# A change to a kernel

A Trainium2 kernel in raw Bass. Each change is traced through the code before it is run; then its result is given, and at the end why.

## The inputs

From the reference program:

~~~python
D_MODEL = 1024
BATCH = 1
SEQ = 128
DEPTH = 4
DEC_BATCH = 1
DEC_SEQ = 128
PAST_LEN = 128
GRID_W = 64
N_MIXERS = 3
N_A = (DEPTH + 2) // 3
N_B = (DEPTH + 1) // 3
N_C = DEPTH // 3
NORM_EPS = 1e-6
D_FF = 256 * ((8 * D_MODEL // 3 + 255) // 256)
FFN_CONV = 3
ML_D_IN = 2 * D_MODEL
ML_HEADS = 4
ML_DK = ML_D_IN // (2 * ML_HEADS)
ML_DV = ML_D_IN // ML_HEADS
ML_CONV = 3
ML_CHUNK = 128
HEAD_DIM = 64
SWA_HEADS = D_MODEL // HEAD_DIM
SWA_KV = SWA_HEADS // 4
SWA_WINDOW = 128
Q_BLOCK = 128
ROPE_BASE = 10000.0
NA_HEADS = D_MODEL // HEAD_DIM
NA_KH = 8
NA_KW = 16
NEG_INF = -1e30
kernel_name = 'hybrid_mlstm_swa_natten_diffusion_step'
~~~

The reference program's inputs, by name, type and shape:

~~~text
x_prompt: float32 [1, 128, 1024]
x_sample: float32 [1, 128, 1024]
state_mlstm_C: float32 [1, 2, 2, 4, 256, 512]
state_mlstm_n: float32 [1, 2, 2, 4, 256]
state_mlstm_m: float32 [1, 2, 2, 4]
cache_swa_k: float32 [1, 1, 4, 128, 64]
cache_swa_v: float32 [1, 1, 4, 128, 64]
cache_na_k: float32 [1, 1, 16, 128, 64]
cache_na_v: float32 [1, 1, 16, 128, 64]
c: float32 [1, 1024]
c_ctx: float32 [1024]
ada_w: float32 [4, 1024, 6144]
ada_b: float32 [4, 6144]
norm_w: float32 [4, 2, 1024]
final_norm_w: float32 [1024]
ffn_w_up: float32 [4, 1024, 5632]
ffn_conv_w: float32 [4, 3, 5632]
ffn_conv_b: float32 [4, 5632]
ffn_w_down: float32 [4, 2816, 1024]
ml_w_up: float32 [2, 1024, 4096]
ml_conv_w: float32 [2, 3, 2048]
ml_conv_b: float32 [2, 2048]
ml_w_qk: float32 [2, 2048, 2048]
ml_w_v: float32 [2, 2048, 2048]
ml_w_gate: float32 [2, 2048, 16]
ml_b_gate: float32 [2, 16]
ml_norm_w: float32 [2, 2048]
ml_skip: float32 [2, 2048]
ml_w_down: float32 [2, 2048, 1024]
swa_w_qkv: float32 [1, 1024, 1536]
swa_sink: float32 [1, 16]
swa_w_o: float32 [1, 1024, 1024]
na_w_qkv: float32 [1, 1024, 3072]
na_rpb: float32 [1, 16, 15, 31]
na_w_o: float32 [1, 1024, 1024]
~~~

## The kernel

This version passes the check below. Parts that the changes do not touch are left out, as marked.

~~~python
import math
import numpy as np
import concourse.bass as bass
import concourse.mybir as mybir
F32 = mybir.dt.float32
F32R = mybir.dt.float32r
ALU = mybir.AluOpType
ACT = mybir.ActivationFunctionType
AX_X = mybir.AxisListType.X
P = 128
D = 1024
DEPTH = 4
T = 128
NS = 2
TOK = NS * T
KD = D // P
# ... lines 17 to 21 left out
MH = 4
DK = DIN // (2 * MH)
DV = DIN // MH
HD = 64
NH = D // HD
# ... lines 27 to 29 left out
TILE = 2048
HALF = TILE // 2
RAW = 4
# ... lines 33 to 35 left out
ADA_TILES = 24
ADA_PHASE = 8
ADA_M = 32
ADA_N = 512
SHIFT1, SCALE1, GATE1, GATE2, SHIFT2, SCALE2 = range(6)
MOD_SOURCE = [0, 1, 2, 5, 3, 4]
# ... lines 42 to 48 stand in the diff
    COL[_name] = _at
# ... lines 50 to 64 stand in the diff
        order.append(tiles[0])
        fill(sum(NORM_FILL.get(q, NO_FILL)))
        order.extend(tiles[1:])
    fill(ADA_PHASE)
    for i in range(DEPTH):
        if MIXER[i] == "mlstm":
            stage([("ml_x", i, t) for t in range(8)], 2 * i)
# ... lines 72 to 78 stand in the diff
            z = [("ml_z", i, t) for t in range(8)]
            order += [z[0], ("ml_C", i, 0)]
            for h in range(MH):
                order.append(z[max(1, 2 * h)])
                fill(HEAD_FILL[i][h])
                if h:
                    order.append(z[2 * h + 1])
                if h + 1 < MH:
# ... lines 87 to 111 left out
        for j in range(2, NJ):
            order += up[2 * j:2 * j + 2]
            if i + 1 < DEPTH:
                fill(FFN_FILL.get(j, 0))
        order += [("ffn_down", i, t) for t in range(11)]
    assert next(adas, None) is None
    return order
ORDER = stream_order()
# ... lines 120 to 127 stand in the diff
    if nk == KD and u < 4 * nk:
        half, rest = divmod(u, 2 * nk)
# ... lines 130 to 135 left out
def units(w, t):
    out = []
    for u in range(16 * t, 16 * t + 16):
        pair, k, rest = unit(u, w.shape[0] // P)
        o = 2 * pair + rest
        out.append(w[k * P:(k + 1) * P, o * P:(o + 1) * P])
    return np.concatenate(out, 1)
def host_tile(tile, w):
    kind, i = tile[0], tile[1]
    j = ML_INDEX.get(i, 0)
    if kind == "ada":
# ... lines 147 to 152 stand in the diff
        return chunked(w["ml_w_up"][j], 0, 8, DIN + 256 * tile[2], 256)
    if kind == "ml_qk":
        return chunked(w["ml_w_qk"][j], 8 * tile[3], 8, 256 * tile[2], 256)
    if kind == "ml_v":
        return chunked(w["ml_w_v"][j], 2 * tile[3], 2, 1024 * tile[2], 1024)
    if kind == "ml_C":
# ... lines 159 to 174 left out
def columns(v):
    return np.asarray(v).reshape(-1, P).T
def host_arrays(w):
# ... lines 178 to 182 left out
    def put(name, a, rows=P):
        a = np.asarray(a, f)
        small[:rows, COL[name]:COL[name] + a.shape[1]] = a
# ... lines 186 to 204 left out
    put("ml_norm_w", columns(w["ml_norm_w"]))
    put("ml_skip", columns(w["ml_skip"]))
    put("n0", columns(w["state_mlstm_n"][0]))
    for j in range(2):
        small[0:MH, COL["m0"] + j] = w["state_mlstm_m"][0, j, 0]
        small[32:32 + MH, COL["m0"] + j] = w["state_mlstm_m"][0, j, 1]
        small[0:16, COL["b_gate"] + j] = w["ml_b_gate"][j]
# ... lines 212 to 217 stand in the diff
    dr = (dq // 64)[None, :] - (dq // 64)[:, None] + 7
    dc = np.clip((dq % 64)[None, :] - (dq % 64)[:, None], -15, 15) + 15
# ... lines 220 to 225 stand in the diff
        "w_gate": np.stack([chunked(w["ml_w_gate"][j], 0, KI, 0, 16) for j in range(2)]),
        "rpb": np.ascontiguousarray(rpb.transpose(1, 0, 2)).reshape(T, NH * T),
        "swa_cache": np.concatenate([np.repeat(w[n][0, 0].transpose(1, 0, 2), 2, axis=1).reshape(T, 2 * KV * HD)
                                     for n in ("cache_swa_k", "cache_swa_v")], 1),
        "na_cache": np.concatenate([w["cache_na_k"][0, 0].transpose(1, 0, 2).reshape(T, D),
                                    w["cache_na_v"][0, 0].transpose(1, 0, 2).reshape(T, D)], 1),
# ... lines 232 to 236 left out
def build(nc, io):
    base = (nc.sbuf_base + 63) // 64 * 64
    KB = 1024
    def sb(name, cols, dt, at, rows=P):
        return nc.alloc_sbuf_tensor_at(name, [rows, cols], dt, offset=base + at)
    raw = [sb(f"raw{r}", TILE, F32, 8 * KB * r) for r in range(RAW)]
# ... lines 243 to 246 left out
    rA, rB, rX, rT, rW = 88 * KB, 120 * KB, 152 * KB, 168 * KB, 184 * KB
# ... lines 248 to 253 left out
    XCS = sb("XCS", KI * TOK, F32, rX)
# ... lines 255 to 268 left out
    hf = [sb(f"hf{b}", 2 * TOK, F32, rT + 8 * KB + 2 * KB * b) for b in range(2)]
    sqa = sb("sqa", 2 * TOK, F32, rT + 8 * KB)
    sq = [sb(f"sq{b}", 2 * TOK, F32, rT + 12 * KB + 2 * KB * b) for b in range(2)]
    wg_raw = sb("wg_raw", KI * 16, F32, rT)
    wg_hi = sb("wg_hi", KI * 16, F32R, rT + 1 * KB)
    wg_lo = sb("wg_lo", KI * 16, F32R, rT + 2 * KB)
    Q = sb("Q", KD * TOK, F32, rT)
# ... lines 276 to 283 stand in the diff
                      for o, name in enumerate(("tg", "tv", "sg", "gt")))
    up = [sb(f"up{b}", 2 * TOK, F32, rW + 2 * KB * b) for b in range(3)]
    G = sb("G", 4 * NJ * TOK, F32R, rA)
    qrow = sb("qrow", NS * D, F32, rA)
    krow = sb("krow", NS * D, F32, rA + 8 * KB)
    vrow = sb("vrow", NS * D, F32, rA + 16 * KB)
    rope_t = sb("rope_t", 512, F32, rA + 28 * KB)
# ... lines 291 to 302 left out
    def small_sb(name, cols, dt=F32, rows=P):
        nonlocal at
        t = sb(name, cols, dt, at, rows)
        at += (cols * 4 + 63) // 64 * 64
        return t
    small = small_sb("small", NSMALL)
    ada_b = small_sb("ada_b", 3 * ADA_N)
    mod_b = small_sb("mod_b", ADA_N)
    coef_a = small_sb("coef_a", KD * NS)
    coef_b = small_sb("coef_b", KD * NS)
    coef_g = [small_sb(f"coef_g{v}", KD * NS) for v in range(2)]
    cond = small_sb("cond", KD * NS)
    cond_wide = small_sb("cond_wide", KD * ADA_M)
    rstd = small_sb("rstd", NS)
    half_pow = small_sb("half_pow", NS)
    var = small_sb("var", NS)
# ... lines 319 to 324 stand in the diff
    m_out = small_sb("m_out", 1)
    n_out = small_sb("n_out", 2 * DK)
    last_e = small_sb("last_e", 2 * MH)
    nsink = small_sb("nsink", NH)
    mx = small_sb("mx", 4)
    nm = small_sb("nm", 4)
    sums = small_sb("sums", 4)
# ... lines 332 to 335 left out
    two = [nc.alloc_psum_tensor(f"ps{b}", [P, 1024], F32) for b in range(4)]
    ps = [two[b // 2][:, 512 * (b % 2):512 * (b % 2) + 512] for b in range(8)]
    ACC, UP, ADA_PS, MISC = ps[0:4], ps[4:6], ps[6], ps[7]
# ... lines 339 to 341 left out
    def sc(name, k=0, n=1, rows=P, r0=0):
        return small[r0:r0 + rows, COL[name] + k:COL[name] + k + n]
    ident = small[:, COL["ident"]:COL["ident"] + P]
    def v3(ap, b):
        return ap.rearrange("p (a b) -> p a b", b=b)
    def halves(u):
        return UPS[u % 3][:, :].rearrange("p (b e t) -> p b e t", e=2, t=TOK)
# ... lines 349 to 355 stand in the diff
        wg_landed wg_hi_done wg_done gates_mm g16_done rows_landed row_dve row_act c_mm
        qk_evac qk_sum st_mm st_evac v_evac_a v_evac_d
# ... lines 358 to 364 left out
    S = {n: nc.alloc_semaphore(n) for n in names}
    raw_landed = [S[f"raw{r}"] for r in range(RAW)]
    def landed(eng, n):
        eng.wait_ge(raw_landed[n % RAW], 16 * (n // RAW + 1))
# ... lines 369 to 405 left out
    class Link:
        def __init__(self, eng, name):
            self.eng, self.sem, self.n = eng, S[name], 0
        def __call__(self, ins):
            ins.then_inc(self.sem, 1)
            self.n += 1
        def wait(self):
            self.eng.wait_ge(self.sem, self.n)
    with nc.Block() as block:
        @block.sync
        def _(sp):
            for n in range(RAW):
                sp.dma_start(raw[n][:, :], io["stream"][n]).then_inc(raw_landed[n], 16)
            for n in range(RAW, NT):
# ... lines 420 to 425 stand in the diff
            sp.wait_ge(S["yrow_a"], 2)
            sp.dma_start(io["y_prompt"][0, :, 0:512], yrow[:, 0:512]).then_inc(S["y_landed"], 16)
            sp.wait_ge(S["yrow_d"], 2)
            sp.dma_start(io["y_prompt"][0, :, 512:D], yrow[:, 512:D]).then_inc(S["y_landed"], 16)
            sp.wait_ge(S["yrow_d"], 4)
            sp.dma_start(io["y_sample"][0, :, 512:D], yrow[:, D + 512:2 * D]).then_inc(S["y_landed"], 16)
        @block.tensor
        def _(pe):
# ... lines 434 to 547 left out
                        mm = pe.matmul(out, w_lo, x_hi, start=False, stop=en, skip_group_check=True)
                    mm.then_inc(S["half_used"], 1)
# ... lines 550 to 557 stand in the diff
                                   raw[r % RAW][:, j * ADA_N:(j + 1) * ADA_N], start=k == 0, stop=k == ADA_PHASE - 1,
                                   skip_group_check=True)
                mm.then_inc(S["ada_used"], 1)
            adas = iter(ADAS)
            def fill(count):
                for _ in range(count):
# ... lines 564 to 570 stand in the diff
            def col(t, k, s=None):
                o = k * TOK + (0 if s is None else s * T)
# ... lines 573 to 612 left out
            def mlstm(i):
# ... lines 614 to 629 left out
                pe.wait_ge(S["xc_lo"], 2 + 8 * (j + 1))
                n0 = INDEX["ml_qk", i, 0, 0]
                for t in range(16):
# ... lines 633 to 640 stand in the diff
                        h, s = hs // 2, hs % 2
                        for c in range(2):
# ... lines 643 to 675 left out
                for h in range(MH):
                    values(i, j, h)
                    if i == 0 or h + 1 < MH:
                        state(j, h)
# ... lines 680 to 689 stand in the diff
                def ready(half):
                    if half < 4:
# ... lines 692 to 743 left out
            def head_rows(j, h):
                q = 4 * j + h
                pe.wait_ge(S["hn_done"], 2 * q + 2)
                pe.wait_ge(S["cn_evac"], 4 * q + (4 if q < 2 * MH - 1 else 0))
# ... lines 748 to 965 left out
            def ffn(i):
# ... lines 967 to 969 left out
                for j in range(NJ):
                    for u in range(2 * j, 2 * j + 2):
                        if u >= 3:
                            pe.wait_ge(S["up_sum"], 2 * NJ * i + u - 2)
                        elif u == 2 and i + 1 == DEPTH:
                            pe.wait_ge(S["cn_evac"], 8 * MH)
# ... lines 976 to 988 left out
            pe.wait_ge(S["cond_done"], 1)
# ... lines 990 to 1002 left out
            for g in range(4):
                if g == 3:
                    square_sums(2 * DEPTH)
                if g < 2:
                    pe.wait_ge(S["x_done"], 5 * (2 * DEPTH - 1) + 3)
# ... lines 1008 to 1015 left out
        def _(act):
            def copy(out, in_, sem, scale=1.0):
                act.activation(out, in_, ACT.Copy, scale=scale).then_inc(S[sem], 1)
            def square(q, pair):
# ... lines 1020 to 1026 left out
                for c in range(parts):
                    if q == 0:
                        act.wait_ge(S["x_loaded"], 16)
# ... lines 1030 to 1056 left out
            def mlstm(i):
                j = ML_INDEX[i]
                act.dma_start(wg_raw[:, :], io["w_gate"][j]).then_inc(S["wg_landed"], 16)
                n0 = INDEX["ml_x", i, 0]
                def silu_hi(t):
                    act.wait_ge(S["conv_done"], 2 + 8 * j + t + 1)
                    act.wait_ge(S["xc_lo"], 8 * j + t + 1)
                    act.wait_ge(S["xcs_done"], 8 * j + t + 1)
                    act.activation(ow[t % 2][:, :], t1[t % 2][:, :], ACT.Silu).then_inc(S["xc_done"], 1)
# ... lines 1066 to 1082 left out
                silu_hi(7)
                n0 = INDEX["ml_qk", i, 0, 0]
# ... lines 1085 to 1090 stand in the diff
                        act.wait_ge(S["g16_done"], j + 1)
                        if j:
                            act.wait_ge(S["row_dve"], ROW_DVE * j)
                        for k, (t, r) in enumerate([(gI, 0), (gF, 0), (gI, 32), (gF, 32)]):
# ... lines 1095 to 1100 left out
                    if g == 3:
                        act.wait_ge(S["row_dve"], ROW_DVE * j + ROW_G)
                        act.activation(RBW[0:36, :], RB[0:36, T:TOK], ACT.Exp,
                                       bias=sc("m0", j, rows=36)).then_inc(S["row_act"], 1)
# ... lines 1105 to 1110 left out
                for g in range(4):
# ... lines 1112 to 1116 left out
                    if g == 0:
                        act.wait_ge(S["row_dve"], ROW_DVE * j + ROW_RB)
                        act.wait_ge(S["row_act"], ROW_ACT * (j + 1))
                        act.dma_start(rows_out[j, :, 0:2 * TOK], RB[0:36, :]).then_inc(S["rows_kept"], 16)
                        act.dma_start(rows_out[j, :, 2 * TOK:2 * TOK + T], RBW[0:36, :]).then_inc(S["rows_kept"], 16)
                act.wait_ge(S["m_done"], 2 * (j + 1))
                for d in range(2):
                    act.dma_start(io["new_m"][0, j, d:d + 1, :].rearrange("a h -> h a"),
# ... lines 1125 to 1130 stand in the diff
                    for t in range(8):
                        split_hi(act, n0 + t + 1)
# ... lines 1133 to 1141 left out
                def z_silu(t):
                    tile_used(act, INDEX["ml_z", i, t])
                    act.wait_ge(S["z_mul"], 8 * j + t + 1)
                    act.activation(t1[t % 2][:, :], UP[t % 2][:, :], ACT.Silu).then_inc(S["z_silu"], 1)
# ... lines 1146 to 1219 left out
            def state(j, h, parts=range(4)):
# ... lines 1221 to 1223 left out
                for e in parts:
                    act.wait_ge(S["cn_mm"], 4 * q + e + 1)
                    copy(c_stage[:, e * DV:(e + 1) * DV], ACC[2 + e % 2][:, :], "cn_evac")
                    if e == 3:
                        act.wait_ge(S["cn_evac"], 4 * q + 4)
                        for d in range(2):
                            act.dma_start(io["new_C"][0, j, d, h].rearrange("(c p) v -> p c v", p=P),
                                          v3(c_stage[:, d * HALF:(d + 1) * HALF], DV)).then_inc(S["c_landed"], 16)
            def normalisers(j):
# ... lines 1233 to 1237 left out
                for h in range(MH):
                    r, o = 32 * (h // 2) + 2 * h, DK * (h % 2)
                    act.dma_start(io["new_n"][0, j, :, h], n_out[r:r + 2, o:o + DK]).then_inc(S["n_landed"], 16)
            def attention(i):
# ... lines 1242 to 1244 left out
                act.dma_start(cache[:, 0:2 * nb * P], io[name + "_cache"]).then_inc(S["cache_landed"], 16)
# ... lines 1246 to 1261 left out
                def exps(u):
# ... lines 1263 to 1266 left out
                    for k in range(4):
# ... lines 1268 to 1271 left out
                        act.activation(Ea[s][:, k * width:(k + 1) * width], src, ACT.Exp, bias=nm[:, k:k + 1],
                                       scale=scale, accum_out=sums[:, k:k + 1]).then_inc(S["exp_done"], 1)
# ... lines 1274 to 1319 left out
                else:
                    act.dma_start(bias[:, :], io["rpb"]).then_inc(S["bias_landed"], 16)
# ... lines 1322 to 1376 left out
            def ffn(i):
# ... lines 1378 to 1400 left out
                for j in range(NJ):
# ... lines 1402 to 1411 left out
                    act.activation(sg[j % 2][:, :], tg[j % 2][:, :], ACT.Silu).then_inc(S["sg_done"], 1)
                gated_hi(NJ - 1)
                project(INDEX["ffn_down", i, 0], 11, 2 * NJ, 2 * i + 2, 1)
            act.dma_start(small[:, :], io["small"]).then_inc(S["loads"], 16)
            act.dma_start(x[:, :], io["x"]).then_inc(S["x_loaded"], 16)
            act.dma_start(ada_b[:, :], io["ada_b"][0]).then_inc(S["adab_landed"], 16)
            act.wait_ge(S["loads"], 16)
            act.activation(cond[:, :], sc("cond", 0, 2 * KD), ACT.Silu).then_inc(S["cond_silu"], 1)
            act.wait_ge(S["cond_silu"], 1)
            act.wait_ge(S["misc_init"], MISC_INIT)
# ... lines 1422 to 1427 stand in the diff
                square(0, pair)
            split_hi(act, 0)
            for i in range(DEPTH):
# ... lines 1431 to 1433 left out
                else:
# ... lines 1435 to 1441 stand in the diff
            for s in range(NS):
# ... lines 1443 to 1447 left out
            act.dma_start(io["y_sample"][0, :, 0:512], yrow[:, D:D + 512]).then_inc(S["y_landed"], 16)
# ... lines 1449 to 1451 left out
        def _(dve):
            link = Link(dve, "dve_link")
            row = Link(dve, "row_dve")
            def copy_mod(i, phase):
                dve.wait_ge(S["ada_used"], INDEX["ada", i, ADA_PHASE * (phase + 1) - 1] + 1)
                dve.wait_ge(S["adab_landed"], 16 * (i + 1))
# ... lines 1458 to 1464 stand in the diff
                    view = ADA_PS[:, :].rearrange("p (b n j r) -> p n j b r", b=4, n=2, j=2)[:, n, :, :, 0:NS]
# ... lines 1466 to 1472 stand in the diff
            def scaled(pair, last):
                o = slice(pair * 512, (pair + 1) * 512)
                co = slice(4 * pair, 4 * pair + 4)
                link.wait()
                ins = dve.tensor_tensor(v3(xa[:, o], T), v3(x[:, o], T), coef_a[:, co].unsqueeze(2).to_broadcast([P, 4, T]),
                                        ALU.mult)
                if last:
                    ins.then_inc(S["xa_done"], 1)
                else:
                    link(ins)
            def residual(r, pair):
                wide = WIDE.index(r) if r in WIDE else None
                if wide is not None and pair < 3:
                    for e in range(2):
                        for c in range(4):
                            k, s = divmod(4 * pair + c, NS)
                            o = slice(k * TOK + s * T, k * TOK + (s + 1) * T)
                            ins = dve.scalar_tensor_tensor(x[:, o], ps[k][:, e * TOK + s * T:e * TOK + (s + 1) * T],
                                                           coef_g[r % 2][:, NS * k + s:NS * k + s + 1], x[:, o],
                                                           ALU.mult, ALU.add)
                        ins.then_inc(S[("x_half", "x_done")[e]], 1)
# ... lines 1494 to 1498 left out
                for c in range(4):
                    o = slice(pair * 512 + c * T, pair * 512 + (c + 1) * T)
                    g = 4 * pair + c
                    ins = dve.scalar_tensor_tensor(x[:, o], bank[:, c * T:(c + 1) * T], coef_g[r % 2][:, g:g + 1], x[:, o],
                                                   ALU.mult, ALU.add)
                    if c == 3 or pair == 3 and c == 1:
                        ins.then_inc(S["x_done"], 1)
                dve.wait_ge(S["x_done"], 5 * r + pair + 1 + pair // 3)
            def inverse_rms(q):
                link.wait()
                dve.wait_ge(S["ssq_mm"], q + 1)
                dve.tensor_scalar(var[:, :], MISC[:, 0:NS], 1.0, D * EPS, ALU.mult, ALU.add).then_inc(S["xvar_done"], 1)
# ... lines 1511 to 1514 left out
            def norm(q):
# ... lines 1516 to 1521 left out
                for g in range(4):
                    if g >= 2:
                        dve.wait_ge(S["h_done"], 4 * q + g - 1)
                    if q:
                        ins = normal(hf[g % 2][:, :], xa, g)
                    else:
                        ins = dve.tensor_tensor(v3(hf[g % 2][:, :], T), v3(xa[:, g * 512:(g + 1) * 512], T),
                                                coef_a[:, 4 * g:4 * g + 4].unsqueeze(2).to_broadcast([P, 4, T]), ALU.mult)
                    ins.then_inc(S["hm_done"], 1)
# ... lines 1531 to 1547 left out
            def side_taps(dst, bank, blk, before, after, half_sem, half_base, done_sem):
# ... lines 1549 to 1552 left out
                for b, (d, p) in enumerate(views):
                    dve.scalar_tensor_tensor(d[:, :, 1:T], p[:, :, 0:T - 1], small[:, before + blk + b:before + blk + b + 1],
                                             d[:, :, 1:T], ALU.mult, ALU.add).then_inc(S[half_sem], 1)
                dve.wait_ge(S[half_sem], half_base)
                for b, (d, p) in enumerate(views):
                    ins = dve.scalar_tensor_tensor(d[:, :, 0:T - 1], p[:, :, 1:T],
                                                   small[:, after + blk + b:after + blk + b + 1],
                                                   d[:, :, 0:T - 1], ALU.mult, ALU.add)
                ins.then_inc(S[done_sem], 1)
            def part(t, base_):
                return t[:, base_ * 512:(base_ + 1) * 512]
            def mlstm(i):
# ... lines 1565 to 1567 left out
                def xc_lo(t):
                    dve.wait_ge(S["xc_hi"], 8 * j + t + 1)
                    dve.tensor_tensor(part(B_lo, t), ow[t % 2][:, :], part(B_hi, t).bitcast(F32),
                                      ALU.subtract).then_inc(S["xc_lo"], 1)
                for t in range(8):
# ... lines 1573 to 1580 left out
                    if t:
                        xc_lo(t - 1)
                    if t == 1:
                        dve.wait_ge(S["wg_hi_done"], j + 1)
# ... lines 1585 to 1592 stand in the diff
                        dve.wait_ge(S["qk_evac"], 16 * j + 2 * done + b + 1)
                        dve.scalar_tensor_tensor(dst[:, o], ACC[g % 2 * 2 + b][:, TOK:2 * TOK], scale, dst[:, o], ALU.mult,
                                                 ALU.add).then_inc(S["qk_sum"], 1)
# ... lines 1596 to 1603 stand in the diff
                        row(dve.tensor_scalar(gM[0:36, :], gF[0:36, :], 0.0, None, ALU.min))
                    if g == 2:
                        dve.wait_ge(S["row_act"], ROW_ACT * j + 2)
                        row.wait()
                        row(dve.tensor_tensor(gM[0:36, :], gM[0:36, :], gA[0:36, :], ALU.subtract))
                        row.wait()
                        def scan(dst, src, add, op, initial):
# ... lines 1611 to 1618 left out
                            row.wait()
                        scan(gb, gM, True, ALU.add, lambda r0, s: 0.0)
                        row(dve.tensor_tensor(gc[0:36, :], gI[0:36, :], gb[0:36, :], ALU.subtract))
                        row.wait()
                        scan(gG, gc, False, ALU.max,
                             lambda r0, s: sc("m0", j, rows=MH, r0=r0) if s else 0.0)
                        dve.wait_ge(S["xcs_done"], 2 + 8 * (j + 1))
                        row(dve.tensor_scalar(RB[0:36, 0:TOK], gG[0:36, :], -1.0, None, ALU.mult))
                        row(dve.scalar_tensor_tensor(RB[0:36, TOK:2 * TOK], gb[0:36, :], -1.0, gG[0:36, :],
                                                     ALU.mult, ALU.subtract))
                        row.wait()
                        if j:
                            dve.wait_ge(S["m_landed"], 32)
                        for r0, last in ((0, TOK + T - 1), (32, TOK)):
# ... lines 1633 to 1642 stand in the diff
                    dve.tensor_copy(dst[:, (b % 2) * 512:(b % 2 + 1) * 512], ACC[b][:, :]).then_inc(S["st_evac"], 1)
                dve.wait_ge(S["c_mm"], j + 1)
# ... lines 1645 to 1662 left out
                dve.wait_ge(S["xcs_done"], 2 + 8 * (j + 1))
                def z_mul(t):
                    dve.wait_ge(S["hc_done"], 4 * j + t // 2 + 1)
                    dve.wait_ge(S["z_silu"], 2 + 8 * j + t + 1)
                    dve.tensor_tensor(part(XCS, t), part(XCS, t), t1[t % 2][:, :], ALU.mult).then_inc(S["z_mul"], 1)
# ... lines 1668 to 1676 left out
                split_c(0)
                split_z(1)
# ... lines 1679 to 1701 stand in the diff
                        split_c(h + 1)
                    else:
                        split_lo(dve, INDEX["ml_down", i, 0])
                    z_lo(2 * h)
                    z_mul(2 * h + 1)
# ... lines 1707 to 1713 stand in the diff
                dve.wait_ge(S[("bc_even", "bc_odd")[h % 2]], 48 * (q // 2 + 1))
                for d, mask in enumerate(("mask_f", "mask_b")):
                    rows = v3(E[h % 2][:, d * TOK:(d + 1) * TOK], T)
                    dve.tensor_tensor(rows, rows, sc(mask, 0, T).unsqueeze(1).to_broadcast([P, NS, T]),
                                      ALU.add).then_inc(S["arg_done"], 1)
                for d in range(2):
                    ins = dve.tensor_tensor(state_queries(h, d), state_queries(h, 1),
                                            wide[h % 2][:, d * T:(d + 1) * T].unsqueeze(1).to_broadcast([P, 2, T]), ALU.mult)
                ins.then_inc(S["qs_done"], 1)
            def reciprocals(j, h):
# ... lines 1724 to 1729 left out
                link.wait()
                link(dve.tensor_tensor(own[:, :], UP[0][:, :], own[:, :], ALU.max))
                link.wait()
                dve.reciprocal(own[:, :], own[:, :]).then_inc(S["den_done"], 1)
            def scaled_queries(j, h):
                q = 4 * j + h
                dve.wait_ge(S["den_done"], q + 1)
                for d in range(2):
                    ins = dve.tensor_tensor(state_queries(h, d), state_queries(h, d),
                                            den[h % 2][:, d * TOK + T:(d + 1) * TOK].unsqueeze(1).to_broadcast([P, 2, T]),
                                            ALU.mult)
                ins.then_inc(S["qs2_done"], 1)
# ... lines 1742 to 1746 left out
            def head(i, j, h):
# ... lines 1748 to 1752 left out
                link.wait()
                for s in range(NS):
                    ins = dve.bn_aggr(mv[:, 2 * s:2 * s + 2], bn[:, 6 * s:6 * s + 6])
                ins.then_inc(S["var_done"], 1)
                dve.wait_ge(S["root_done"], q + 1)
                dve.wait_ge(S["var_done"], q + 1)
                for s in range(NS):
                    dve.tensor_scalar(hn[:, s * DV:(s + 1) * DV], ACC[s][:, :], mv[:, 2 * s:2 * s + 1],
                                      rstd[:, s:s + 1], ALU.subtract, ALU.mult).then_inc(S["hn_done"], 1)
            def head_columns(j, h):
                q = 4 * j + h
                dve.wait_ge(S["ht_mm"], q + 1)
                for f in range(4):
                    k = 4 * h + f
                    o = slice(k * TOK, (k + 1) * TOK)
                    ins = dve.scalar_tensor_tensor(XCS[:, o], ACC[2 + f // 2][:, (f % 2) * TOK:(f % 2 + 1) * TOK],
                                                   sc("ml_norm_w", j * KI + k), XCS[:, o], ALU.mult, ALU.add)
                ins.then_inc(S["hc_done"], 1)
            def rope(t, c0, count):
# ... lines 1772 to 1783 left out
                link.wait()
                dve.tensor_tensor(t[:, c0:c0 + w], rope_t[:, 0:w], rope_u[:, 0:w], ALU.add).then_inc(S["roped"], 1)
            def attention(i):
# ... lines 1787 to 1791 left out
                def rows(t, hh, bank):
                    dve.tensor_copy(t[:, D + hh * 512:D + (hh + 1) * 512], bank[:, :]).then_inc(S["row_d"], 1)
# ... lines 1794 to 1799 left out
                def maxima(u):
# ... lines 1801 to 1808 left out
                    else:
# ... lines 1810 to 1815 left out
                        link.wait()
                        link(dve.tensor_reduce(mx[:, :], v3(Sa[:, :], TOK), AX_X, ALU.max))
                    link.wait()
# ... lines 1819 to 1824 left out
                    else:
                        dve.tensor_scalar(nm[:, :], mx[:, :], -1.0 if s else -HD ** -0.5, None,
                                          ALU.mult).then_inc(S["nm_done"], 1)
                def reciprocals(u):
                    w = 8 * a + u
                    dve.wait_ge(S["exp_done"], 4 * w + 4)
                    if a == 0:
                        dve.wait_ge(S["esink_done"], w + 1)
                        link(dve.tensor_tensor(sums[:, :], sums[:, :], esink[:, :], ALU.add))
                        link.wait()
# ... lines 1835 to 1845 left out
                if a == 0:
# ... lines 1847 to 1849 left out
                    for s in range(NS):
                        dve.tensor_copy(
                            krow[:, s * 512:(s + 1) * 512].rearrange("p (h e d) -> p h e d", e=2, d=HD),
                            ACC[s][:, 0:256].rearrange("p (h e d) -> p h e d", e=1, d=HD)
                            .to_broadcast([P, KV, 2, HD])).then_inc(S["row_k"], 1)
                    link(dve.tensor_scalar(nsink[:, :], sc("sink", 0, NH), -1.0, None, ALU.mult))
# ... lines 1856 to 1964 left out
            def ffn(i):
# ... lines 1966 to 1971 left out
                def sum_up(u):
# ... lines 1973 to 1975 left out
                    dve.tensor_tensor(t, halves(u)[:, :, 1], t, ALU.add).then_inc(S["up_sum"], 1)
                    split_lo(dve, n0 + u + 2, (1,))
                split_lo(dve, n0 + 1)
                for j in range(NJ):
# ... lines 1980 to 1998 left out
                    dve.tensor_tensor(gt[j % 2][:, :], sg[j % 2][:, :], tv[j % 2][:, :], ALU.mult).then_inc(S["gt_done"], 1)
                gated_lo(NJ - 1)
                if i + 1 == DEPTH:
                    link(dve.tensor_copy(v3(coef_a[:, :], NS), sc("final_w", 0, KD).unsqueeze(2)
                                         .to_broadcast([P, KD, NS])))
# ... lines 2004 to 2006 left out
            dve.wait_ge(S["misc_init"], MISC_INIT)
            dve.wait_ge(S["loads"], 16)
# ... lines 2009 to 2015 left out
            link.wait()
# ... lines 2017 to 2024 left out
            dve.wait_ge(S["ssq_mm"], 2 * DEPTH + 1)
            dve.tensor_scalar(var[:, :], MISC[:, 0:NS], 1.0, D * EPS, ALU.mult, ALU.add).then_inc(S["xvar_done"], 1)
            dve.wait_ge(S["rstd_done"], 2 * DEPTH + 1)
            for s in range(NS):
                for g in range(2, 4):
                    dve.wait_ge(S["yt_mm"], g + 1)
                    dve.tensor_scalar(y_columns(s, g), ROWS[g][:, s * TOK:(s + 1) * TOK], rstd[:, s:s + 1], None,
                                      ALU.mult).then_inc(S["yrow_d"], 1)
        @block.gpsimd
        def _(pool):
            chain = Link(pool, "pool_chain")
            zeroed = [gI, gF, gA, gM, gb, gc, gG, gz]
            for t in zeroed:
                pool.memset(t[:, :], 0.0).then_inc(S["misc_init"], 1)
            pool.memset(half_pow[:, :], -0.5).then_inc(S["misc_init"], 1)
            assert len(zeroed) + 1 == MISC_INIT
            pool.memset(credit[0:1, 6:7], 0.0).then_inc(S["xcs_done"], 2)
            pool.wait_ge(S["misc_init"], MISC_INIT)
            pool.wait_ge(S["loads"], 16)
            def square_total(q):
                done = 3 * q
                for k in range(3):
# ... lines 2047 to 2053 left out
                    pool.tensor_tensor(out, a, b, ALU.add).then_inc(S["sqa_done"], 1)
            def norm(q, shift=True):
# ... lines 2056 to 2058 left out
                for g in range(4 if shift else 0):
                    pool.wait_ge(S["hm_done"], 4 * q + g + 1)
                    t = v3(hf[g % 2][:, :], T)
                    pool.tensor_tensor(t, t, coef_b[:, 4 * g:4 * g + 4].unsqueeze(2).to_broadcast([P, 4, T]),
                                       ALU.add).then_inc(S["hf_done"], 1)
            for i in range(DEPTH):
                norm(2 * i)
                if MIXER[i] == "mlstm":
                    j = ML_INDEX[i]
                    for t in range(8):
# ... lines 2069 to 2071 left out
                        pool.tensor_tensor(v3(XCS[:, t * 512:(t + 1) * 512], TOK), v3(ow[t % 2][:, :], TOK),
                                           skip.unsqueeze(2).to_broadcast([P, 2, TOK]),
                                           ALU.mult).then_inc(S["xcs_done"], 1)
                    for h in range(MH):
# ... lines 2076 to 2080 left out
                        pool.tensor_tensor(v3(Pw[h % 2][:, :], TOK), v3(E[h % 2][:, :], TOK),
                                           weights.to_broadcast([P, 2, TOK]), ALU.mult).then_inc(S["p_done"], 1)
# ... lines 2083 to 2108 left out
def kernel(**inputs):
# ... lines 2110 to 2114 left out
    io = {}
    for k, a in arrays.items():
        io[k[3:]] = nc.dram_tensor(k, a.shape, F32, kind="ExternalInput").ap()
    for name, shape in OUTPUTS:
        io[name] = nc.dram_tensor(f"out_{name}", shape, F32, kind="ExternalOutput").ap()
# ... lines 2120 to 2122 left out
~~~

## The check

Each version is built for the chip and then run in the instruction-level simulator with its race detector on. The run must end, and the outputs must be finite and agree with the reference within bounds. A version can fail by a data race, a semaphore race, a deadlock, NaN or inf, wrong values, a read of memory that it has not written, or a refusal by the build. The simulator fills memory that was never written with NaN and refuses most reads of bytes that still belong to an earlier tile.

## Change 1, to the kernel above

~~~diff
--- before.py
+++ after.py
@@ -42,7 +42,7 @@
 _SMALL = [("ident", 128), ("mask_f", 128), ("mask_b", 128), ("na_mask", 128), ("ones", 1), ("cos", 64),
           ("sin", 64), ("ffn_conv_w", DEPTH * 3 * FB), ("ffn_conv_b", DEPTH * FB), ("norm_w", DEPTH * 2 * KD),
           ("ml_conv_w", 2 * 3 * KI), ("ml_conv_b", 2 * KI), ("ml_norm_w", 2 * KI), ("ml_skip", 2 * KI),
-          ("n0", 2 * 16), ("m0", 2), ("b_gate", 2), ("sink", NH), ("final_w", KD), ("cond", 2 * KD)]
+          ("n0", 2 * 16), ("m0", 2), ("b_gate", 2), ("sink", NH), ("final_w", KD), ("cond", 2 * KD), ("ada_c", 2 * 2 * KD)]
 COL = {}
 _at = 0
 for _name, _n in _SMALL:
@@ -50,15 +50,17 @@
     _at += _n
 NSMALL = _at
 NORM_FILL = {0: (0, 0, 2), **{q: (1, 1, 3) for q in range(1, 2 * DEPTH - 1)}, 1: (0, 1, 4)}
-CONV_FILL = {0: 3, 3: 3}
+CONV_FILL = {0: 3, 3: 2}
 V_FILL = 1
-HEAD_FILL = {0: [2, 3, 3, 2], 3: [2, 2, 2, 1]}
+HEAD_FILL = {0: [2, 0, 0, 0], 3: [0, 0, 0, 0]}
+COLUMN_LAYERS = [0, 3]
 FFN_FILL = {2: 1, 3: 1, 4: 1}
 NO_FILL = (0, 0, 0)
 WIDE = [r for r in range(2 * DEPTH) if r % 2 or MIXER[r // 2] == "mlstm"]
 def stream_order():
     order = []
-    adas = iter([("ada", i, g) for i in range(DEPTH) for g in range(ADA_TILES)])
+    adas = iter([("ada", i, g) for i in range(DEPTH)
+                 for g in range(2 * ADA_PHASE if i in COLUMN_LAYERS else ADA_TILES)])
     def fill(count):
         order.extend(next(adas) for _ in range(count))
     def stage(tiles, q):
@@ -72,7 +74,9 @@
             qk = [("ml_qk", i, g, k) for g in range(8) for k in range(2)]
             order.append(qk[0])
             fill(CONV_FILL[i])
-            order += qk[1:]
+            order.append(qk[1])
+            for g in range(8):
+                order += [("ada_column", i, g)] + qk[2 * g + 2:2 * g + 4]
             order += [("ml_v", i, 0, t) for t in range(8)]
             fill(V_FILL)
             order += [("ml_v", i, 1, t) for t in range(8)]
@@ -120,8 +124,11 @@
 NT = len(ORDER)
 POS = {tile: n for n, tile in enumerate(ORDER)}
 ADAS = [tile for tile in ORDER if tile[0] == "ada"]
-MAIN = [tile for tile in ORDER if tile[0] != "ada"]
-INDEX = {tile: n for tiles in (MAIN, ADAS) for n, tile in enumerate(tiles)}
+COLUMNS = [tile for tile in ORDER if tile[0] == "ada_column"]
+MAIN = [tile for tile in ORDER if tile[0] not in ("ada", "ada_column")]
+INDEX = {tile: n for tiles in (MAIN, ADAS, COLUMNS) for n, tile in enumerate(tiles)}
+def mod_index(i, phase):
+    return 3 * i + phase - sum(l < i for l in COLUMN_LAYERS)
 def chunked(w, k0, nk, c0, nc):
     return w[k0 * P:(k0 + nk) * P, c0:c0 + nc].reshape(nk, P, nc).transpose(1, 0, 2).reshape(P, nk * nc)
 def unit(u, nk):
@@ -147,6 +154,9 @@
         p, k = divmod(tile[2], ADA_PHASE)
         rows = w["ada_w"][i][k * P:(k + 1) * P]
         return np.concatenate([rows[:, v * D:(v + 1) * D] for v in MOD_SOURCE[2 * p:2 * p + 2]], 1)
+    if kind == "ada_column":
+        o = P * tile[2]
+        return np.concatenate([w["ada_w"][i][:, v * D + o:v * D + o + P].T for v in MOD_SOURCE[4:6]], 1)
     if kind == "ml_x":
         return chunked(w["ml_w_up"][j], 0, 8, 256 * tile[2], 256)
     if kind == "ml_z":
@@ -212,6 +222,8 @@
     put("final_w", columns(w["final_norm_w"]))
     put("sink", np.broadcast_to(w["swa_sink"][0][HEAD_ORDER], (P, NH)))
     put("cond", np.stack([columns(w["c_ctx"]), columns(w["c"][0])], 2).reshape(P, 2 * KD))
+    put("ada_c", np.concatenate([columns(w["ada_b"][i].reshape(6, D)[v]) for i in COLUMN_LAYERS
+                                 for v in MOD_SOURCE[4:6]], 1))
     ada_b = np.zeros((DEPTH, 4, 32, 3, ADA_N), f)
     ada_b[:, :, 0:NS] = w["ada_b"].reshape(DEPTH, 6, D)[:, MOD_SOURCE].reshape(DEPTH, 3, 4, 1, ADA_N).transpose(0, 2, 3, 1, 4)
     dq = np.arange(T)
@@ -220,6 +232,7 @@
     rpb = w["na_rpb"][0][HEAD_ORDER][:, dr, dc]
     return {
         "stream": stream, "small": small,
+        "cond_rows": np.concatenate([w["c_ctx"].reshape(-1), w["c"][0].reshape(-1)]).reshape(16, P).astype(f),
         "x": np.concatenate([w["x_prompt"][0], w["x_sample"][0]], 0).T.reshape(KD, P, TOK).transpose(1, 0, 2)
              .reshape(P, KD * TOK),
         "ada_b": ada_b.reshape(DEPTH, P, 3 * ADA_N),
@@ -276,8 +289,8 @@
     K = sb("K", KD * TOK, F32, rT + 8 * KB)
     t1 = [sb(f"t1_{b}", 2 * TOK, F32, rW + 2 * KB * b) for b in range(2)]
     ow = [sb(f"ow{b}", 2 * TOK, F32, rW + 4 * KB + 2 * KB * b) for b in range(2)]
-    RB = sb("RB", 2 * TOK, F32, rW)
-    RBW = sb("RBW", T, F32, rW + 2 * KB)
+    cond_all = sb("cond_all", NS * D, F32, rW)
+    cond_out = nc.dram_tensor("cond_out", (16, P), F32, kind="Internal").ap()
     wide = [sb(f"wide{b}", 2 * T, F32, rW + 4 * KB + KB * b) for b in range(2)]
     rows_out = nc.dram_tensor("rows_out", (2, 36, 2 * TOK + T), F32, kind="Internal").ap()
     tg, tv, sg, gt = ([sb(f"{name}{b}", 2 * TOK, F32, rX + 4 * KB * o + 2 * KB * b) for b in range(2)]
@@ -319,6 +332,9 @@
     bn = small_sb("bn", NS * 6)
     mv = small_sb("mv", NS * 2)
     ccol = small_sb("ccol", NS * 36)
+    RB, RBW = small_sb("RB", 2 * TOK), small_sb("RBW", T)
+    dots = small_sb("dots", 2 * KD * NS)
+    cond_row = small_sb("cond_row", P, rows=16)
     gI, gF, gA, gM, gb, gc, gG = (small_sb(n, TOK) for n in ("gI", "gF", "gA", "gM", "gb", "gc", "gG"))
     g16 = small_sb("g16", TOK)
     gz = small_sb("gz", T)
@@ -349,7 +365,7 @@
     def beside(t, g, e):
         return t[:, g * 1024:(g + 1) * 1024].rearrange("p (k e t) -> p k e t", e=2, t=TOK)[:, :, e]
     names = """raw0 raw1 raw2 raw3 hi_done lo_done half_used
-        loads x_loaded cond_silu cond_zero cond_done ada_used misc_init
+        loads x_loaded cond_silu cond_zero cond_done ada_used dot_done condr_landed condr_silu condr_kept conda_landed misc_init
         adab_landed modb_done modT_mm modT_done
         sq_done sqa_done ssq_mm xvar_done pool_chain rstd_done rbc_mm hm_done hf_done hhi_done h_done x_done x_half dve_link
         xm_hi xm_lo t1_done conv_half conv_done xc_done xc_hi xc_lo xcs_done
@@ -420,6 +436,8 @@
                 last = ORDER[n - RAW]
                 if last[0] == "ada":
                     sp.wait_ge(S["ada_used"], INDEX[last] + 1)
+                elif last[0] == "ada_column":
+                    sp.wait_ge(S["dot_done"], 4 * INDEX[last] + 4)
                 else:
                     sp.wait_ge(S["lo_done"], 2 * INDEX[last] + 2)
                 sp.dma_start(raw[n % RAW][:, :], io["stream"][n]).then_inc(raw_landed[n % RAW], 16)
@@ -550,8 +568,8 @@
             def ada(i, g):
                 phase, k = divmod(g, ADA_PHASE)
                 r = POS["ada", i, g]
-                if k == 0 and 3 * i + phase:
-                    pe.wait_ge(S["modT_done"], 3 * i + phase)
+                if k == 0 and i + phase:
+                    pe.wait_ge(S["modT_done"], mod_index(i, phase))
                 landed(pe, r)
                 for j in range(4):
                     mm = pe.matmul(ADA_PS[32 * j:32 * j + ADA_M, 0:ADA_N], cond_wide[:, k * ADA_M:(k + 1) * ADA_M],
@@ -564,7 +582,7 @@
                     _, i, g = next(adas)
                     ada(i, g)
             def mod_rows(i, phase):
-                pe.wait_ge(S["modb_done"], 3 * i + phase + 1)
+                pe.wait_ge(S["modb_done"], mod_index(i, phase) + 1)
                 for b in range(4):
                     mm = pe.transpose(ADA_PS[:, b * P:(b + 1) * P], mod_b[:, b * P:(b + 1) * P], ident)
                 mm.then_inc(S["modT_mm"], 1)
@@ -633,8 +651,6 @@
                     if t % 2 == 0 and 4 * j + t // 2 >= 2:
                         pe.wait_ge(S["qk_sum"], 2 * (8 * j + t // 2) - 2)
                     queries_keys(n0 + t, 8 * (t % 2), ACC[t // 2 % 2 * 2:t // 2 % 2 * 2 + 2])
-                    if t == 3 and i:
-                        mod_rows(i, 1)
                 pe.wait_ge(S["qk_sum"], 16 * (j + 1))
                 for b in range(2):
                     for hs in range(4 * b, 4 * b + 4):
@@ -680,10 +696,8 @@
                     fill(HEAD_FILL[i][h])
                     gate_z(max(1, 2 * h))
                     head_rows(j, h)
-                    if h == 0 and i == 0:
+                    if h == 0:
                         mod_rows(i, 1)
-                    if h + 1 == MH:
-                        mod_rows(i, 2)
                     if h:
                         gate_z(2 * h + 1)
                 n0 = INDEX["ml_down", i, 0]
@@ -1085,6 +1099,11 @@
                 for g in range(4):
                     split_hi(act, n0 + 2 * g + 1)
                     if g == 0:
+                        act.wait_ge(S["condr_kept"], 16)
+                        act.wait_ge(S["xc_lo"], 2 + 8 * (j + 1))
+                        act.wait_ge(S["xcs_done"], 2 + 8 * (j + 1))
+                        act.dma_start(cond_all[:, :], cond_out.rearrange("a b -> (a b)").unsqueeze(0)
+                                      .to_broadcast([P, NS * D])).then_inc(S["conda_landed"], 16)
                         act.wait_ge(S["gates_mm"], j + 1)
                         act.activation(g16[0:16, :], MISC[0:16, 0:TOK], ACT.Identity,
                                        bias=sc("b_gate", j, rows=16)).then_inc(S["g16_done"], 1)
@@ -1125,6 +1144,7 @@
                                   m_out[32 * d:32 * d + MH, :]).then_inc(S["m_landed"], 16)
                 act.wait_ge(S["rows_kept"], 32 * (j + 1))
                 act.wait_ge(S["st_mm"], 4 * (j + 1))
+                act.wait_ge(S["dot_done"], 32 * (j + 1))
                 state_rows(j, 0)
                 for half in range(2):
                     n0 = INDEX["ml_v", i, half, 0]
@@ -1422,6 +1442,11 @@
             copy(cond_wide[:, :], gz[:, 0:1].to_broadcast([P, KD * ADA_M]), "cond_zero")
             act.wait_ge(S["cond_zero"], 1)
             copy(v3(cond_wide[:, :], ADA_M)[:, :, 0:NS], v3(cond[:, :], NS), "cond_done")
+            act.dma_start(cond_row[:, :], io["cond_rows"]).then_inc(S["condr_landed"], 16)
+            act.wait_ge(S["condr_landed"], 16)
+            act.activation(cond_row[:, :], cond_row[:, :], ACT.Silu).then_inc(S["condr_silu"], 1)
+            act.wait_ge(S["condr_silu"], 1)
+            act.dma_start(cond_out, cond_row[:, :]).then_inc(S["condr_kept"], 16)
             for k, name in enumerate(("z_silu",)):
                 act.activation(credit[0:1, 4 + k:5 + k], sc("ones", rows=1), ACT.Copy).then_inc(S[name], 2)
             for pair in range(4):
@@ -1435,7 +1460,7 @@
                     attention(i)
                 norm(2 * i + 1)
                 if i + 1 < DEPTH:
-                    act.wait_ge(S["modb_done"], 3 * i + 3)
+                    act.wait_ge(S["modb_done"], mod_index(i + 1, 0))
                     act.dma_start(ada_b[:, :], io["ada_b"][i + 1]).then_inc(S["adab_landed"], 16)
                 ffn(i)
             act.wait_ge(S["rstd_done"], 2 * DEPTH + 1)
@@ -1458,7 +1483,7 @@
                 dve.tensor_tensor(mod_b[:, :], ADA_PS[:, :], ada_b[:, phase * ADA_N:(phase + 1) * ADA_N],
                                   ALU.add).then_inc(S["modb_done"], 1)
             def mod_columns(i, phase):
-                dve.wait_ge(S["modT_mm"], 3 * i + phase + 1)
+                dve.wait_ge(S["modT_mm"], mod_index(i, phase) + 1)
                 if phase != 1 and link.n:
                     link.wait()
                 for n, coef in enumerate(coef_g if phase == 1 else (coef_b, coef_a)):
@@ -1466,7 +1491,7 @@
                     ins = dve.tensor_copy(coef[:, :].rearrange("p (j b s) -> p j b s", j=2, b=4), view)
                 ins.then_inc(S["modT_done"], 1)
                 if phase != 1:
-                    dve.wait_ge(S["modT_done"], 3 * i + phase + 1)
+                    dve.wait_ge(S["modT_done"], mod_index(i, phase) + 1)
                     nw = sc("norm_w", (2 * i + phase // 2) * KD, KD)
                     link(dve.scalar_tensor_tensor(v3(coef_a[:, :], 2), v3(coef_a[:, :], 2), 1.0,
                                                   nw.unsqueeze(2).to_broadcast([P, KD, 2]), ALU.add, ALU.mult))
@@ -1585,8 +1610,20 @@
                         dve.tensor_tensor(wg_lo[:, :], wg_raw[:, :], wg_hi[:, :].bitcast(F32),
                                           ALU.subtract).then_inc(S["wg_done"], 1)
                 xc_lo(7)
-                if i:
-                    copy_mod(i, 1)
+                def dot(g, n):
+                    tile = ("ada_column", i, g)
+                    r = POS[tile]
+                    if n == 0:
+                        landed(dve, r)
+                        if g == 0:
+                            dve.wait_ge(S["conda_landed"], 16 * (j + 1))
+                    for s in range(NS):
+                        o = (n * KD + g) * NS + s
+                        if g + n + s:
+                            dve.wait_ge(S["dot_done"], 32 * j + 4 * g + 2 * n + s)
+                        dve.scalar_tensor_tensor(two[2][:, :], raw[r % RAW][:, n * D:(n + 1) * D], 1.0,
+                                                 cond_all[:, s * D:(s + 1) * D], ALU.mult, ALU.mult,
+                                                 accum_out=dots[:, o:o + 1]).then_inc(S["dot_done"], 1)
                 def with_low(dst, g, done, scale):
                     for b in range(2):
                         o = slice(g * 512 + b * TOK, g * 512 + (b + 1) * TOK)
@@ -1596,8 +1633,6 @@
                 n0 = INDEX["ml_qk", i, 0, 0]
                 for g in range(4):
                     split_lo(dve, n0 + 2 * g + 1)
-                    if g == 2 and i:
-                        mod_columns(i, 1)
                     if g == 1:
                         dve.wait_ge(S["rows_landed"], 64 * (j + 1))
                         row(dve.scalar_tensor_tensor(gA[0:36, :], gF[0:36, :], -1.0, gF[0:36, :], ALU.mult, ALU.max))
@@ -1633,10 +1668,17 @@
                             dve.tensor_scalar(m_out[r0:r0 + MH, :], RB[r0:r0 + MH, last:last + 1], -1.0, None,
                                               ALU.mult).then_inc(S["m_done"], 1)
                     split_lo(dve, n0 + 2 * g + 2)
+                    dot(g, 0)
                     with_low(Q, g, g, DK ** -0.5)
+                    dot(g, 1)
                 for g in range(4):
                     splits(n0 + 8 + 2 * g, 2)
+                    dot(4 + g, 0)
+                    if g == 3:
+                        dot(4 + g, 1)
                     with_low(K, g, 4 + g, 1.0)
+                    if g < 3:
+                        dot(4 + g, 1)
                 for b in range(4):
                     dve.wait_ge(S["st_mm"], 4 * j + b + 1)
                     dst = (ST, knat)[b // 2]
@@ -1679,23 +1721,19 @@
                 head(i, j, 0)
                 queries(j, 1)
                 split_c(1)
-                if i == 0:
-                    copy_mod(i, 1)
+                copy_mod(i, 1)
                 head_columns(j, 0)
                 z_mul(0)
                 split_z(2)
                 z_mul(1)
                 z_lo(0)
                 z_lo(1)
-                if i == 0:
-                    mod_columns(i, 1)
+                mod_columns(i, 1)
                 for h in range(1, MH):
                     head(i, j, h)
                     if h + 1 < MH:
                         queries(j, h + 1)
                     split_z(2 * h + 1)
-                    if h + 1 == MH:
-                        copy_mod(i, 2)
                     head_columns(j, h)
                     z_mul(2 * h)
                     if h + 1 < MH:
@@ -1707,7 +1745,16 @@
                     z_lo(2 * h + 1)
                     if h + 1 < MH:
                         split_z(2 * h + 2)
-                mod_columns(i, 2)
+                link.wait()
+                dve.wait_ge(S["dot_done"], 32 * (j + 1))
+                for n, coef in enumerate((coef_b, coef_a)):
+                    o = (2 * j + n) * KD
+                    link(dve.tensor_tensor(v3(coef[:, :], NS), v3(dots[:, n * KD * NS:(n + 1) * KD * NS], NS),
+                                           sc("ada_c", o, KD).unsqueeze(2).to_broadcast([P, KD, NS]), ALU.add))
+                link.wait()
+                link(dve.scalar_tensor_tensor(v3(coef_a[:, :], NS), v3(coef_a[:, :], NS), 1.0,
+                                              sc("norm_w", (2 * i + 1) * KD, KD).unsqueeze(2).to_broadcast([P, KD, NS]),
+                                              ALU.add, ALU.mult))
                 project(INDEX["ml_down", i, 0], 8, KI, 2 * i)
             def arguments(j, h):
                 q = 4 * j + h
~~~

### Trace

1. The hunks in order, without judgement.
- `_SMALL` gains `ada_c`, 32 columns.
- The fill tables shrink. Layers 0 and 3 (`COLUMN_LAYERS`) get 16 ada tiles, and eight `ada_column` tiles enter their streams.
- `COLUMNS`, `INDEX`, `mod_index`, `host_tile`, `ada_c` and `cond_rows` are host-side.
- RB and RBW move to the small area. `cond_all` (8 KiB) sits at rW, and DRAM `cond_out`, `dots` and `cond_row` are new.
- Five semaphores are new: dot_done, condr_landed, condr_silu, condr_kept, conda_landed.
- SP frees column slots by dot_done.
- PE, ACT and DVE use `mod_index`. Phase 2 leaves the mLSTM layers, and phase 1 of layer 3 moves to head 0.
- ACT loads `cond_all`, waits for the dots before `state_rows`, and prepares `cond_row`.
- DVE runs `dot` into `two[2]` (banks 4 and 5), and builds coef_b and coef_a from `dots`.

2. Ada count. Layer 0 loses 3+3+2=8. Layer 3 loses 1 (conv) and 7 (heads), also 8. The generator loses 2*8=16, so `assert next(adas, None) is None` still holds. Layer 0 has 8 at the start, then 2 (norm), 3 (conv), 1 (V) and 2 (head 0), 16 in all, before `mod_rows(0, 1)`. Layer 3 phase 1 gets 5+2+1=8 by the V fill, also before its `mod_rows`. The count closes.

3. Numbering. `mod_index` gives (0,0)=0, (0,1)=1, (1,0..2)=2..4, (2,0..2)=5..7, (3,0)=8, (3,1)=9: dense and in stream order. The first ada of (1,0) waits modT_done 2, which both layer-0 columns supply. The ada_b reload waits modb_done 2, 5 and 8, each the end of a layer. The wait `3 * i + 3` would have hung at 3, but it was changed. In layer 3 the t==3 `mod_rows` and the matching DVE copy and columns go together; all three return at head 0, in the order layer 0 used. No orphaned wait appears.

4. Ring of four slots: can SP and DVE block each other? With C_g at position c, the stream is qk(2g+1) at c-1, qk(2g+2) at c+1, qk(2g+3) at c+2 and C(g+1) at c+3. DVE does `split_lo(n0 + 2 * g + 2)` before `dot(g, 0)`.
- The tile at c+1 needs the slot of c-3, which is C(g-1). Both its dots ran in the previous trip, so `4 * INDEX[last] + 4` is met.
- The tile at c+2 needs qk(2g), and the one at c+3 needs qk(2g+1); both were split earlier.
- Trip 0 needs only qk and ada releases.
- Last trip: ml_v tile 0 follows C7 and needs C6 released. `dot(6, 1)` comes after `with_low(K, 2, 6)` and before the g=3 splits.
- Layer 3 has INDEX 8..15, so thresholds 36..64, matching 32*j. `splits` is left out, but its tiles continue this pattern.
No cycle is found.

5. Dots against `cond_all`. Are the bytes ready and free? `cond_all` takes rW to rW+8 KiB, over t1 and ow, and wide. ACT waits `xc_lo` 2+8*(j+1) and `xcs_done` 2+8*(j+1). Each count is eight per layer plus two credits, the totals existing waits use. So the last ow reads by DVE and Pool are done. The last Silu read of t1 precedes xc_hi and hence xc_lo. DVE waits `conda_landed` 16*(j+1) before the first dot, and later dots follow through dot_done.
Afterwards wide is refilled by `state_rows`, which follows ACT's `dot_done` 32*(j+1). z_silu writes t1 later on ACT. Does ACT wait on something behind itself? At g=0 it waits only for xc_lo(7) and Pool, both ahead of any dot. This closes.

6. The conditioning rows. `cond_row` is loaded, waited at 16, activated in place, waited at 1, stored, and `condr_kept` is waited before the broadcast read of `cond_out`. The Trainium skill's DMA page says a dependent DMA needs the first one's completion semaphore; that wait is present. Rows 0..7 are c_ctx and 8..15 are c, so flattened column s*D+k is condition s. A source may repeat, so the broadcast is legal.

7. PSUM. `two[2]` is UP[0] and UP[1]. Before the dots, UP's conv readers are finished, since t1, conv and xc precede xc_lo(7). During the dots PE writes ACC, MISC and ADA_PS, that is banks 0-3, 7 and 6. After them, could PE write UP too early? PE waits `qk_sum` 16*(j+1), and its last increment comes from `with_low(K, 3, 7)`, placed after `dot(7, 1)` because of `if g == 3`. VectorE is strict FIFO by the skill's TensorE page, so those writes have ended. The bank overlap closes. Consecutive dots into one output are held by waits 32*j+4*g+2*n+s; at g=n=s=0 none is needed.

8. Operand rules. A dot reads two SBUF fp32 inputs, both starting at partition 0, and writes fp32 PSUM. The skill's PSUM page allows 4-byte VectorE writes. The output spans two banks; the one-bank limit there is for matmul. `accum_out` is one SBUF column. What the accumulator combines with is builder behaviour: the lines do not show it, and a sum is the natural meaning.

9. Values. Tile rows hold output channel 128*g+p, and columns hold 1024 inputs for shift, then scale. `o = (n * KD + g) * NS + s` matches `v3(..., NS)`. ada_c offset (2*j+n)*KD matches the host list order. MOD_SOURCE[4:6] is (3, 4), shift2 then scale2, matching (coef_b, coef_a). norm_w column (2*i+1)*KD equals the old phase-2 index. Coefficients agree.

10. Coefficient hazards. The final block takes `link.wait()` and `dot_done` 32*(j+1), writes both through `link`, waits, then updates coef_a through `link`. `scaled` starts with `link.wait()`, so its reads are ordered. Pool's coef_b read waits hm_done, which DVE raises after that wait. The old norm's readers finished long before. `dots` of layer 0 is read before layer 3 rewrites it on the same engine.

11. Space. Small-area growth: small 6720 to 6848 bytes if FB is 44 (+128), RB 2048, RBW 512, dots 128, cond_row 512; 3328 bytes in all. The visible old small tensors add to about 28032 bytes. The start of `at` and lines 332-335 are left out. If it starts at 192 KiB, the end is 196608+28032+3328=227968, plus the unseen few and the base, against 229376. About 1.4 KiB remains before the unseen parts. With a 208 KiB limit that start would already have failed before the change, so the limit or start must differ. No overflow is shown, but the margin may be thin.

12. RB and RBW reuse. Layer 3 rewrites RB after ACT's rows_kept 32 wait in layer 0, long before. The move removes an overlap with t1. This closes.

13. Weighing. No fault is met. The riskiest new access is the dot's write to banks 4 and 5, closed by `qk_sum` following `dot(7, 1)`; next is `cond_all` over t1 and ow, closed by the xc_lo, xcs_done and dot_done waits. What remains is the unseen SBUF start and the `accum_out` form. The forecast is a pass.

Verdict before the run: it passes the check (chance of passing: 80 in 100).

### Result

The version passed the check. It also gave the right result on a Trainium2 chip.

## Why change 1 passed

A near version failed with a data race:

~~~text
RaceCondition: Single-core race (core 0)
WRITE(XCS_65) without proper synchronization with prior op READ(cond_row_100) that updates condr_kept to 16, but this WRITE only waited on condr_kept >= 0. The prior op is SDMA packets on HWDGE queue of Activation (qActDynamicHW) engines 0,1,2,3,4,5,6,7,8,9,10,11,12,13,14,15 (#4 on engine 0).
Prior Instruction I-12406 : ACT DMACopy wait:S[condr_silu]>=1 out=[dt.float32@cond_out_set:[[128, 16], [1, 128]]] in=[dt.float32@cond_row_100_set:[[128, 16], [1, 128]]] queue=qActDynamicHW mode=Copy oob_is_err=True cce_op=AluOpType.bypass single_packet=False ant_dge_precooked=True  update:S[condr_kept]+=16
[cut]
~~~

From that version to this one (the hunks that bear on the fault; 5 others are left out):

~~~diff
--- before.py
+++ after.py
@@ -291,5 +291,4 @@
     ow = [sb(f"ow{b}", 2 * TOK, F32, rW + 4 * KB + 2 * KB * b) for b in range(2)]
     cond_all = sb("cond_all", NS * D, F32, rW)
-    cond_row = sb("cond_row", P, F32, rX, 16)
     cond_out = nc.dram_tensor("cond_out", (16, P), F32, kind="Internal").ap()
     wide = [sb(f"wide{b}", 2 * T, F32, rW + 4 * KB + KB * b) for b in range(2)]
@@ -336,4 +335,5 @@
     RB, RBW = small_sb("RB", 2 * TOK), small_sb("RBW", T)
     dots = small_sb("dots", 2 * KD * NS)
+    cond_row = small_sb("cond_row", P, rows=16)
     gI, gF, gA, gM, gb, gc, gG = (small_sb(n, TOK) for n in ("gI", "gF", "gA", "gM", "gb", "gc", "gG"))
     g16 = small_sb("g16", TOK)
~~~

The weak point is where `cond_row` lives. ACT stores it with `act.dma_start(cond_out, cond_row[:, :])`, and a DMA reads its source after issue. The bytes stay busy until `condr_kept` reaches 16.

The near version had `cond_row = sb("cond_row", P, F32, rX, 16)`, and `XCS = sb("XCS", KI * TOK, F32, rX)` starts at the same offset. The message names that pair: a WRITE to XCS_65 against the READ of cond_row_100, with "this WRITE only waited on condr_kept >= 0". The writing instruction is cut. It is likely Pool's skip multiply, which increments `xcs_done`.

The only printed wait on `condr_kept` is on ACT, before the broadcast into `cond_all`. It protects `cond_out`, but not a writer of rX that is not ordered after this wait.

This version uses `cond_row = small_sb("cond_row", P, rows=16)`. `small_sb` advances `at`, so the row has its own bytes and no later tensor writes them. That removes the need for another wait.

The deciding rule comes from the message: an engine's write over bytes an unfinished DMA reads must be ordered after that DMA's completion. Five other hunks differ and are not printed here; their separate effect is not run.

The trace in hindsight. Step 6 checked load, SiLU, store and broadcast, and step 11 counted `cond_row` among the small tensors. Neither said that its own bytes are what spare it a wait against XCS, so the near fault was missed as a risk; step 13 named banks 4 and 5 instead.

Step 5 is false in "it waits only for xc_lo(7) and Pool": at g == 0 ACT also waits `condr_kept` 16 and `gates_mm`, then `g16_done`, and `row_dve` when j is nonzero. The other numbers recount correctly, 3328 and 28032 bytes included.

Step 4 rested on the left-out `splits`, step 7 on left-out PE lines, step 8 on a guess about `accum_out`, step 11 on an unseen start. The result settles that the build fits and the accumulated values are right.

To carry over. When a change adds a buffer that a DMA reads, check which tensors share its bytes and whether each later writer is ordered after that DMA's completion; a wait on one engine does not cover a writer on another engine that is not ordered after it.
